# A change to a kernel

A Trainium2 kernel in raw Bass. Each change is traced through the code before it is run; then its result is given, and at the end why.

## The inputs

From the reference program:

~~~python
D_MODEL = 1024
BATCH = 1
SEQ = 1024
DEPTH = 1
DEC_BATCH = 8
DEC_SEQ = 4
PAST_LEN = 512
PAGE_SIZE = 128
N_HEADS_ATT = 8
HEAD_DIM = 64
D_ATT = N_HEADS_ATT * HEAD_DIM
D_CONV = D_MODEL - D_ATT
CONV_WIDTH = 31
Q_BLOCK = 128
D_IN = 3 * D_ATT + N_HEADS_ATT + 2 * D_CONV
PEER_HEADS = 8
PEER_N_KEYS = 128
PEER_N_EXPERTS = PEER_N_KEYS * PEER_N_KEYS
PEER_QUERY_DIM = 256
PEER_HALF = PEER_QUERY_DIM // 2
PEER_TOPK = 16
PEER_TOKEN_BLOCK = 128
EPS = 1e-6
FORGET_BIAS_INIT = 3.0
kernel_name = 'hymba_fox_conformer_peer_adaln_step'
~~~

The reference program's inputs, by name, type and shape:

~~~text
x_prompt: float32 [1, 1024, 1024]
x_sample: float32 [8, 4, 1024]
c_prompt: float32 [1, 1024]
c_sample: float32 [8, 1024]
cache_k: float32 [1, 40, 128, 8, 64]
cache_v: float32 [1, 40, 128, 8, 64]
cache_logf: float32 [1, 40, 128, 8]
state_conv: float32 [1, 8, 30, 512]
page_table: int32 [8, 4]
norm1_g: float32 [1, 1024]
norm2_g: float32 [1, 1024]
w_ada: float32 [1, 1024, 6144]
b_ada: float32 [1, 6144]
w_in: float32 [1, 1024, 2568]
b_f: float32 [1, 8]
b_glu: float32 [1, 1024]
q_norm_g: float32 [1, 64]
k_norm_g: float32 [1, 64]
conv_w: float32 [1, 31, 512]
conv_b: float32 [1, 512]
conv_ln_g: float32 [1, 512]
conv_ln_b: float32 [1, 512]
w_o: float32 [1, 1024, 1024]
peer_w_query: float32 [1, 1024, 2048]
peer_sub_keys: float32 [1, 8, 2, 128, 128]
peer_u: float32 [1, 16384, 1024]
peer_v: float32 [1, 16384, 1024]
~~~

## The kernel

This version passes the check below. Parts that the changes do not touch are left out, as marked.

~~~python
from contextlib import ExitStack
import concourse.bass as bass
from concourse import mybir
F32 = mybir.dt.float32
BF16 = mybir.dt.bfloat16
I32 = mybir.dt.int32
U32 = mybir.dt.uint32
ALU = mybir.AluOpType
ACT = mybir.ActivationFunctionType
X = mybir.AxisListType.X
P = 128
D = 1024
DC = D // P
SEQ = 1024
NB = SEQ // P
NS = 8
QS = 4
TS = NS * QS
H = 8
HD = 64
DA = H * HD
CC = 4
W = 31
# ... lines 24 to 27 left out
AUG = HD + 2
def rows(t):
    return TS if isinstance(t, int) and t == 0 else P
class Own:
    def __init__(self, eng, sem):
        self.eng, self.sem, self.base, self.n = eng, sem, 0, 0
    def start(self, base):
        self.base, self.n = base, 0
    def step(self, ins):
        ins.then_inc(self.sem, 1)
        self.n += 1
    def settle(self):
        self.eng.wait_ge(self.sem, self.base + self.n)
    def carry(self):
        self.eng.sem_inc(self.carrier, 1)
    def do(self, ins):
        self.step(ins)
        self.settle()
def condition(nc, I, S, K):
    with ExitStack() as ctx:
        sb = lambda n, s, d=F32: ctx.enter_context(nc.sbuf_tensor(n, s, d))
        sem = lambda n: ctx.enter_context(nc.semaphore(n))
# ... lines 50 to 53 left out
        gS, gate, gate_s = sb("gS", [P, 2, DC, TS]), sb("gate", [P, 2, D]), sb("gate_s", [TS, 2, D])
# ... lines 55 to 63 left out
        modT, sgT, ident = K["modT"], K["sgT"], K["ident"]
# ... lines 65 to 146 left out
def project(nc, I, O, S, K):
    with ExitStack() as ctx:
        sb = lambda n, s, d=F32: ctx.enter_context(nc.sbuf_tensor(n, s, d))
        sem = lambda n: ctx.enter_context(nc.semaphore(n))
        w_in = sb("w_in", [P, DC, DIN])
        xb = sb("xb", [P, D])
# ... lines 153 to 163 left out
        qTb = sb("qTb", [P, H, P])
        kTb = sb("kTb", [P, H, P])
        eg = sb("eg", [P, CC, P])
        uT = sb("uT", [P, CC, P])
# ... lines 168 to 175 left out
        w_sem, small_in, x_in = sem("p_w"), sem("p_small"), sem("p_x")
# ... lines 177 to 185 left out
        own_v, own_a, own_p, cst = sem("p_ownv"), sem("p_owna"), sem("p_ownp"), sem("p_cst")
        OV, OA = 17, 1
        OVN, OAN = 4, 1
        ident = K["ident"]
# ... lines 190 to 478 left out
def sampled(nc, I, O, S, K):
    NP = 4
    with ExitStack() as ctx:
        sb = lambda n, s, d=F32: ctx.enter_context(nc.sbuf_tensor(n, s, d))
        sem = lambda n: ctx.enter_context(nc.semaphore(n))
        psum = lambda n: ctx.enter_context(nc.psum_tensor(n, [P, 512], F32))
# ... lines 485 to 492 left out
        qT = sb("s_qT", [P, CC, TS])
# ... lines 494 to 511 left out
        Pm = sb("Pm", [P, 2, 512 + TS])
# ... lines 513 to 521 left out
        small_in, idx_ready, cst, own_v = sem("s_small"), sem("s_idx"), sem("s_cst"), sem("s_own")
        k_in = [sem(f"s_k{i}") for i in range(2)]
# ... lines 524 to 526 left out
        q_ready, s_done, masks_done, m_ready, e_done = sem("s_q"), sem("s_s"), sem("s_mk"), sem("s_m"), sem("s_e")
# ... lines 528 to 530 left out
        ident = K["ident"]
# ... lines 532 to 543 left out
        def _(pool):
# ... lines 545 to 567 left out
            at = lambda n: bass.IndirectOffsetOnAxis(idx[:, n:n + 1], 0)
# ... lines 569 to 577 left out
        def _(act):
# ... lines 579 to 584 left out
            def soft(g):
                act.wait_ge(m_ready, g + 1)
                act.activation(Pm[:, g, 0:512], SG[g][:, :], ACT.Exp, bias=sm[:, g, 2:3], accum_out=sm[:, g, 3:4])
                act.activation(Pm[:, g, 512:], So[:, g, :], ACT.Exp, bias=sm[:, g, 2:3],
                               accum_out=sm[:, g, 4:5]).then_inc(e_done, 1)
# ... lines 590 to 595 left out
        def _(v):
            own = Own(v, own_v)
            v.wait_ge(pt_in, 16)
            v.wait_ge(cst, 8)
            own.do(v.tensor_copy(lanef[:, :], lane[:, :]))
            v.tensor_scalar(idx[:, :], pt[:, :], float(P), lanef[:, 0:1], ALU.mult, ALU.add).then_inc(idx_ready, 1)
# ... lines 602 to 607 left out
            v.wait_ge(cst, 14)
# ... lines 609 to 615 left out
            v.sem_inc(q_ready, 1)
            def keys(n):
# ... lines 618 to 622 left out
                for c in range(0, CC, 2):
                    v.wait_ge(kt_done, CC * n + c + 1)
                    if n >= 2:
                        v.wait_ge(s_done, n - 1)
                    v.tensor_copy(KT[:, n % 2, c, :], T[c % 2][:, :]).then_inc(kt_dve, 1)
            def soft(g):
                v.wait_ge(s_done, 4 * g + 4)
# ... lines 630 to 634 left out
                v.tensor_scalar(sm[:, g, 2:3], sm[:, g, 5:6], -1.0, None, ALU.mult).then_inc(m_ready, 1)
                v.wait_ge(e_done, g + 1)
                own.do(v.tensor_tensor(sm[:, g, 6:7], sm[:, g, 3:4], sm[:, g, 4:5], ALU.add))
                own.do(v.reciprocal(sm[:, g, 7:8], sm[:, g, 6:7]))
            def weigh(g):
# ... lines 640 to 643 left out
                v.sem_inc(pt_ready, 1)
# ... lines 645 to 653 left out
            v.sem_inc(masks_ready, 1)
# ... lines 655 to 665 left out
        def _(pe):
# ... lines 667 to 676 left out
            def score(n):
                g, o = n // 4, slice(32 * (n % 4), 32 * (n % 4) + 32)
                hq = lambda a, m: a[:, m, :, :].rearrange("p h q -> p (h q)")
                pe.wait_ge(k_in[n % 2], 16 * NP * (n // 2 + 1))
# ... lines 681 to 697 left out
                pe.matmul(so, hq(L, n), later32[:, :], start=False, stop=True).then_inc(s_done, 1)
            def values(g):
                pe.wait_ge(e_done, g + 1)
                for j in range(NP):
                    pe.transpose(AT[:, j * P:(j + 1) * P], Pm[:, g, j * P:(j + 1) * P], ident[:, :])
                pe.transpose(SO[0:TS, 0:P], Pm[:, g, 512:], ident[:, :]).then_inc(pt_done, 1)
# ... lines 704 to 725 left out
NK = 128
TOP = 16
SLOTS = H * TOP
RING = 8
DG = 4
NG = SLOTS
NG_S = NG * TS // P
S_CONV = 2 * H
S_X1 = S_CONV + 12
S_ROUTE = S_X1 + 7
# ... lines 736 to 750 stand in the diff
        sem = lambda n: ctx.enter_context(nc.semaphore("t_" + n))
        psum = lambda n, w: ctx.enter_context(nc.psum_tensor(n, [P, w], F32))
        ring = sb("ring", [P, RING, 2 * D])
        w_o = sb("w_o", [P, DC, D])
        wq = [sb(f"wq{i}", [P, DC, 2 * NK]) for i in range(2)]
        subk = sb("subk", [P, H, 2, NK])
        V = sb("V", [P, NB, DA])
        kh = [sb(f"kh{i}", [AUG, SEQ]) for i in range(2)]
        qTb = sb("t_qT", [AUG, H, P])
        gate = [sb(f"gate{i}", [P, D]) for i in range(2)]
        h2n = sb("h2n", [P, D])
        h2c = sb("h2c", [P, D])
        xb = sb("t_xb", [P, D])
        Pm = sb("t_Pm", [P, SEQ])
        PTs = sb("t_PT", [P, SEQ])
        fT = sb("fT", [P, DC, P])
        win = sb("win", [P, CC, P + W - 1])
        yac = sb("yac", [P, CC, P])
        mask = sb("mask", [P, SEQ], BF16)
        cw = sb("cw", [P, CC, W])
        cv = sb("cv", [P, 3, CC])
# ... lines 772 to 778 left out
        idxn = sb("idxn", [P, SLOTS], I32)
        idxc = sb("idxc", [P, SLOTS], I32)
# ... lines 781 to 792 left out
        fold = sb("fold", [P, TS])
        io16 = sb("io16", [P, TOP])
        io16i = sb("io16i", [P, TOP], I32)
        top = sb("top", [P, H, TOP])
        SS, TT, YY = psum("SS", SEQ), psum("TT", SEQ), psum("YY", D)
        V0, M0 = psum("V0", 512), psum("M0", 512)
        once_in, cst, own_v, own_a = sem("once"), sem("cst"), sem("own_v"), sem("own_a")
# ... lines 800 to 810 stand in the diff
        ms_ready, r0_ready, att_ready, yn_ready = sem("ms"), sem("r0"), sem("att"), sem("yn")
        attT_done, ynT_done, attT_ready, z_ready, catc_ready = sem("attT"), sem("ynT"), sem("attTr"), sem("z"), sem("catc")
        wo_done, x1_ready, ss_ready, xs_ready, x1T_done = sem("wo"), sem("x1"), sem("ss"), sem("xs"), sem("x1T")
        fT_ready, h2_done, h2_ready = sem("fTr"), sem("h2d"), sem("h2")
        qd_done, qh_ready, sc_done, sc_ready = sem("qd"), sem("qh"), sem("scd"), sem("scr")
# ... lines 816 to 834 stand in the diff
                n = H * t + h
                if n >= 2:
# ... lines 837 to 926 stand in the diff
            def rsqrt(count, r, src, ln, out):
                act.wait_ge(ms_ready, count)
# ... lines 929 to 940 stand in the diff
                                       accum_out=mx[:, 2, s // 2:s // 2 + 1]).then_inc(e_done, 1)
                    else:
                        act.wait_ge(pt_done, n)
                        act.activation(PTs[:, 0:nk], TT[:, 0:nk], ACT.Copy).then_inc(pts_ready, 1)
                yl = PTs[0:r, 512:1024]
                if s == S_CONV + 1:
                    act.wait_ge(yT_done, t + 1)
                    act.activation(yl, M0[0:r, :], ACT.Identity, accum_out=stt[0:r, 0, 0:1]).then_inc(y_sum, 1)
                if s == S_CONV + 3:
# ... lines 950 to 957 stand in the diff
                    rsqrt(2 * t + 1, r, stt[0:r, 0, 3:4], stt[0:r, 0, 4:5], stt[0:r, 0, 5:6])
                if s == S_CONV + 8:
                    act.wait_ge(ynT_done, t + 1)
                    for c in range(CC):
                        own.step(act.activation(ez[:, c, 0:r], M0[:, c * P:c * P + r], ACT.Identity,
                                                scale=cv[:, 1, c:c + 1], bias=cv[:, 2, c:c + 1]))
                    own.settle()
                    act.activation(yac[:, :, 0:r], ez[:, :, 0:r], ACT.Exp, scale=-1.0).then_inc(z_ready, 1)
                if s == S_X1 + 1:
                    act.wait_ge(x1_ready, t + 1)
# ... lines 968 to 974 stand in the diff
                                           scale=sgT[:, 1, c, 0:1], bias=modT[:, 24 + c, 0:1])
# ... lines 976 to 989 stand in the diff
                    else:
                        act.activation(qh[:, :, :], made, ACT.Copy).then_inc(qh_ready, 1)
# ... lines 992 to 998 stand in the diff
                if s == S_GATE + 1:
                    act.wait_ge(sh_ready, t + 1)
# ... lines 1001 to 1007 stand in the diff
        @block.vector
        def _(v):
            own = Own(v, own_v)
            own.carrier = carrier_v
# ... lines 1012 to 1016 left out
            def taps(ks, r, rows_of, out_of):
                for k in ks:
                    for c in range(CC):
                        if k:
                            v.wait_ge(own.sem, own.base + own.n - CC + 1)
                            own.step(v.scalar_tensor_tensor(out_of(c), rows_of(c, k), cw[:, c, k:k + 1], out_of(c),
                                                            ALU.mult, ALU.add))
                        else:
# ... lines 1025 to 1031 stand in the diff
                    own.do(v.tensor_tensor(o, i, sgT[:, 1, c, 1:M].unsqueeze(2).to_broadcast([P, NS, QS]), ALU.mult))
                    own.do(v.tensor_tensor(o, o, modT[:, 24 + c, 1:M].unsqueeze(2).to_broadcast([P, NS, QS]), ALU.add))
                own.do(v.tensor_copy(fT[:, :, r:P].rearrange("p c (q t) -> p c q t", t=r),
                                     fT[:, :, 0:r].unsqueeze(2).to_broadcast([P, DC, P // r - 1, r])))
                v.sem_inc(fT_ready, 1)
            def choose(t, h):
                v.wait_ge(sc_ready, H * t + h + 1)
# ... lines 1039 to 1047 left out
                v.sem_inc(sc_free, 1)
# ... lines 1049 to 1074 left out
                    own.step(v.tensor_tensor(eq[:, g, :, :], eq[:, g, :, :],
                                             bix[:, g, :].unsqueeze(1).to_broadcast([P, TOP, TOP]), ALU.mult))
                own.settle()
# ... lines 1078 to 1117 stand in the diff
                        own.carry()
                        own.do(v.tensor_tensor_reduce(out=Pm[:, 0:nk], in0=SS[:, 0:nk], in1=mask[:, 0:nk], scale=1.0,
# ... lines 1120 to 1137 stand in the diff
                if s == S_CONV + 2:
                    v.wait_ge(y_sum, t + 1)
                    v.tensor_scalar(a[:, 1:2], a[:, 0:1], -1.0 / DA, None, ALU.mult).then_inc(nmu_ready, 1)
                if s == S_CONV + 4:
                    v.wait_ge(ssq_ready, t + 1)
                    v.tensor_scalar(a[:, 3:4], a[:, 2:3], 1.0 / DA, EPS, ALU.mult, ALU.add).then_inc(ms_ready, 1)
# ... lines 1144 to 1148 left out
                if s == S_CONV + 9:
                    v.wait_ge(z_ready, t + 1)
                    own.do(v.tensor_scalar(yac[:, :, 0:r], yac[:, :, 0:r], 1.0, None, ALU.add))
                    own.do(v.reciprocal(yac[:, :, 0:r], yac[:, :, 0:r]))
                    v.tensor_tensor(fT[:, CC:DC, 0:r], ez[:, :, 0:r], yac[:, :, 0:r], ALU.mult).then_inc(catc_ready, 1)
# ... lines 1154 to 1162 stand in the diff
                    v.wait_ge(ss_ready, t + 1)
                    v.tensor_scalar(a[:, 3:4], a[:, 2:3], 1.0 / D, EPS, ALU.mult, ALU.add).then_inc(ms_ready, 1)
                if s == S_X1 + 4:
# ... lines 1166 to 1175 stand in the diff
                                           gs[:, 0, :].unsqueeze(2).to_broadcast([P, H, TOP]), ALU.subtract))
                    v.sem_inc(sh_ready, 1)
                if s == S_GATE + 2:
                    v.wait_ge(eg_ready, t + 1)
                    own.do(v.tensor_reduce(gs[:, 0, :], gn[:, :, :], X, ALU.add))
# ... lines 1181 to 1191 stand in the diff
                else:
                    v.tensor_copy(gc[:, :], flat)
# ... lines 1194 to 1283 stand in the diff
                    for c in range(CC):
                        mm = pe.transpose(M0[:, c * P:c * P + r], Pm[0:r, 512 + c * P:512 + (c + 1) * P], ident[0:r, 0:r])
                    mm.then_inc(ynT_done, 1)
                if s in (S_CONV + 10, S_CONV + 11):
# ... lines 1288 to 1291 left out
                if s == S_X1 + 5:
# ... lines 1293 to 1295 left out
                    mm.then_inc(x1T_done, 1)
                if s == S_ROUTE:
                    pe.wait_ge(fT_ready, t + 1)
                    for c in range(DC):
                        mm = pe.transpose(TT[:, c * P:(c + 1) * P], fT[:, c, :], ident[:, :])
                    mm.then_inc(h2_done, 1)
# ... lines 1302 to 1308 stand in the diff
                    mm.then_inc(sc_done, 1)
                if S_ROUTE <= s < S_ROUTE + H:
# ... lines 1311 to 1316 left out
                    mm.then_inc(qd_done, 1)
            def project_out(g, chunks, r):
                for k in chunks:
                    mm = pe.matmul(TT[0:r, g * 512:(g + 1) * 512], fT[:, k, 0:r], w_o[:, k, g * 512:(g + 1) * 512],
# ... lines 1321 to 1329 stand in the diff
                                   ring[:, k % RING, D + g * 512:D + (g + 1) * 512],
                                   start=(k == 0), stop=(k == groups_of(e) - 1), skip_group_check=True)
                mm.then_inc(v_done, 1)
            def group(e, k):
                if k:
                    sums(e, k - 1)
# ... lines 1336 to 1361 stand in the diff
    with ExitStack() as ctx:
        K = {}
        for name, shape in (("ident", [P, P]), ("tri", [P, P]), ("ones", [P, P]), ("modT", [P, 48, M]),
                            ("sgT", [P, 2, DC, M])):
            K[name] = ctx.enter_context(nc.sbuf_tensor(name, shape, F32))
# ... lines 1367 to 1370 left out
_OUTS = [("y_prompt", (SEQ, D)), ("y_sample", (TS, D)), ("k_prompt", (SEQ, DA)), ("v_prompt", (SEQ, DA)),
# ... lines 1372 to 1375 left out
_SCRATCH = {"uT": (P, CC, W - 1 + SEQ), "uTs": (P, CC, TS), "qT": (AUG, H, SEQ), "kT": (AUG, H, SEQ),
            "qTs": (P, CC, TS), "kTs": (P, CC, TS), "attTs": (P, CC, TS), "x1": (NB + 1, P, D),
            "gate": (2, P, D), "gate_s": (2, TS, D)}
def kernel(**inputs):
# ... lines 1380 to 1400 left out
    feed, I = {}, {}
    for n, a in arrays.items():
        feed[f"{n}_dram"] = a = np.ascontiguousarray(a)
        I[n] = nc.dram_tensor(f"{n}_dram", a.shape, mybir.dt.from_np(a.dtype), kind="ExternalInput").ap()
    O = {n: nc.dram_tensor(f"{n}_dram_out", s, F32, kind="ExternalOutput").ap() for n, s in _OUTS}
    S = {n: nc.dram_tensor(f"{n}_scratch", s, F32, kind="Internal").ap() for n, s in _SCRATCH.items()}
    S["mask"] = nc.dram_tensor("mask_scratch", (P, 2 * SEQ - P), BF16, kind="Internal").ap()
# ... lines 1408 to 1410 left out
~~~

## The check

Each version is built for the chip and then run in the instruction-level simulator with its race detector on. The run must end, and the outputs must be finite and agree with the reference within bounds. A version can fail by a data race, a semaphore race, a deadlock, NaN or inf, wrong values, a read of memory that it has not written, or a refusal by the build. The simulator fills memory that was never written with NaN and refuses most reads of bytes that still belong to an earlier tile.

## Change 1, to the kernel above

~~~diff
--- before.py
+++ after.py
@@ -736,15 +736,16 @@
 S_GATE = S_ROUTE + H + 2
 STEPS = S_GATE + 3
 PLAN = [3] * 14 + [4] * 2 + [2, 1, 1, 1, 2, 2, 1, 1, 2, 2, 2, 2] + [2, 1, 1, 1, 1, 2, 2] + [2, 2] + [5] * 7 + [6] + [2, 2, 0]
-PLAN_S = [1] * 32 + [0] * (STEPS - 32)
 LOWEST = -3.0e38
-ONCE = 16 * 11
+ONCE = 16 * 8
 OA = 6
-OV0, OVT = 359, 341
-def before(e):
-    return 0 if isinstance(e, int) and e == 0 else NG * (e - 1) + NG_S
+OVT = 341
+def some(n):
+    return not isinstance(n, int) or n > 0
+def height(t):
+    return TS if isinstance(t, int) and t == NB else P
 def groups_of(e):
-    return NG_S if isinstance(e, int) and e == 0 else NG
+    return NG_S if isinstance(e, int) and e == NB else NG
 def tail(nc, I, O, S, K):
     with ExitStack() as ctx:
         sb = lambda n, s, d=F32: ctx.enter_context(nc.sbuf_tensor(n, s, d))
@@ -800,11 +801,11 @@
         g_in = [sem(f"g{i}") for i in range(RING)]
         quarter_copied = sem("quarter")
         idx_copied, dot_done, gelu_done, diag_done, v_done = (sem("idxc"), sem("dot"), sem("gelu"), sem("diag"), sem("v"))
-        carrier_v, carrier, ue_free, yg_done = sem("carrier_v"), sem("carrier"), sem("ue_free"), sem("yg")
+        carrier_v, carrier, yg_done = sem("carrier_v"), sem("carrier"), sem("yg")
         q_in, win_in, mask_in, x_in = sem("q_in"), sem("win_in"), sem("mask_in"), sem("x_in")
         k_in = [sem(f"k{i}") for i in range(2)]
         wq_in = [sem(f"wq{i}") for i in range(2)]
-        gate_in = [sem(f"gate{i}") for i in range(2)]
+        smp_in, gate_in = sem("smp"), sem("gate")
         x1_out, x1_in, y_out, m_out = sem("x1_out"), sem("x1_in"), sem("y_out"), sem("m_out")
         s_done, m_ready, e_done, pt_done, pts_ready, pv_done = (sem("s"), sem("m"), sem("e"), sem("pt"), sem("pts"), sem("pv"))
         conv_done, yT_done, y_sum, nmu_ready, ssq_ready = sem("conv"), sem("yT"), sem("ysum"), sem("nmu"), sem("ssq")
@@ -816,19 +817,17 @@
         idx_ready, sh_ready, eg_ready, route_ready, cur_ready = sem("idx"), sem("shr"), sem("eg"), sem("route"), sem("cur")
         sc_free, y_ready, st_in, stT_done, ue_ready = sem("scf"), sem("y"), sem("st_in"), sem("stT"), sem("ue")
         ident = K["ident"]
-        state = ring[0:120, 0, 0:2 * DA].rearrange("p (g c) -> p g c", g=2)
-        ue = ring[:, 1, 0:CC * NS * (W - 1 + QS)].rearrange("p (c n w) -> p c n w", c=CC, n=NS)
+        state = V[0:120, 0:2, :]
+        ue = V[:, 2:, :].rearrange("p b n -> p (b n)")[:, 0:CC * NS * (W - 1 + QS)]\
+            .rearrange("p (c n w) -> p c n w", c=CC, n=NS)
         modT, sgT = K["modT"], K["sgT"]
         block = ctx.enter_context(nc.Block())
         @block.sync
         def _(sp):
-            loads = ((w_o[:, :, :], I["w_o"].rearrange("(k p) n -> p k n", p=P)),
-                     (subk[:, :, :, :], I["subkT"]), (cw[:, :, :], I["conv_wT"]), (cv[:, :, :], I["conv_v"]),
-                     (fT[:, 0:CC, 0:TS], S["attTs"]), (ue[:, :, :, W - 1:], S["uTs"].rearrange("p c (n q) -> p c n q", n=NS)),
-                     (state, I["state_conv"].rearrange("n w c -> (n w) c").rearrange("(g p) c -> p g c", g=2)),
-                     (xb[0:TS, :], I["x_sample"]), (gate[0][0:TS, :], S["gate_s"][0]), (gate[1][0:TS, :], S["gate_s"][1]),
-                     (V[:, :, :], O["v_prompt"].rearrange("(b p) n -> p b n", p=P)))
-            for dst, src in loads[4:] + loads[:4]:
+            for dst, src in ((V[:, :, :], O["v_prompt"].rearrange("(b p) n -> p b n", p=P)),
+                             (cw[:, :, :], I["conv_wT"]), (cv[:, :, :], I["conv_v"]), (xb[:, :], I["x_prompt"][0:P, :]),
+                             (gate[0][:, :], S["gate"][0]), (gate[1][:, :], S["gate"][1]),
+                             (w_o[:, :, :], I["w_o"].rearrange("(k p) n -> p k n", p=P)), (subk[:, :, :, :], I["subkT"])):
                 sp.dma_start(dst, src).then_inc(once_in, 16)
             wqv = I["w_query"].rearrange("(k p) n -> p k n", p=P)
             def load_wq(t, h):
@@ -837,90 +836,94 @@
                     sp.wait_ge(qd_done, n - 1)
                 sp.dma_start(wq[n % 2][:, :, :], wqv[:, :, h * 2 * NK:(h + 1) * 2 * NK]).then_inc(wq_in[n % 2], 16)
             def load_k(t, h):
-                n, nk = H * (t - 1) + h, keys_of(t)
+                n, nk = H * t + h, keys_of(t)
                 if n >= 2:
                     sp.wait_ge(s_done, n - 1)
                 sp.dma_start(kh[n % 2][:, 0:nk], S["kT"][:, h, 0:nk]).then_inc(k_in[n % 2], 16)
             def prefetch(t):
-                b, nk = t - 1, keys_of(t)
-                if t >= 2:
-                    sp.wait_ge(s_done, H * (t - 1))
-                    sp.wait_ge(m_ready, H * (t - 1))
+                nk = keys_of(t)
+                if t:
+                    sp.wait_ge(s_done, H * t)
+                    sp.wait_ge(m_ready, H * t)
                     sp.wait_ge(conv_done, t)
-                sp.dma_start(qTb[:, :, :], S["qT"][:, :, b * P:(b + 1) * P]).then_inc(q_in, 16)
-                sp.dma_start(mask[:, 0:nk], S["mask"][:, SEQ - P - b * P:SEQ - P - b * P + nk]).then_inc(mask_in, 16)
-                sp.dma_start(win[:, :, :], S["uT"][:, :, b * P:b * P + P + W - 1]).then_inc(win_in, 16)
+                sp.dma_start(qTb[:, :, :], S["qT"][:, :, t * P:(t + 1) * P]).then_inc(q_in, 16)
+                sp.dma_start(mask[:, 0:nk], S["mask"][:, SEQ - P - t * P:SEQ - P - t * P + nk]).then_inc(mask_in, 16)
+                sp.dma_start(win[:, :, :], S["uT"][:, :, t * P:t * P + P + W - 1]).then_inc(win_in, 16)
                 load_k(t, 0)
                 load_k(t, 1)
+            def load_sampled():
+                sp.wait_ge(pv_done, H * NB)
+                sp.dma_start(state, I["state_conv"].rearrange("n w c -> (n w) c").rearrange("(g p) c -> p g c", g=2))\
+                    .then_inc(smp_in, 16)
+                sp.dma_start(ue[:, :, :, W - 1:], S["uTs"].rearrange("p c (n q) -> p c n q", n=NS)).then_inc(smp_in, 16)
+                sp.wait_ge(qd_done, H * NB)
+                sp.dma_start(fT[:, 0:CC, 0:TS], S["attTs"]).then_inc(smp_in, 16)
+                sp.wait_ge(x1_ready, NB)
+                sp.dma_start(gate[0][0:TS, :], S["gate_s"][0]).then_inc(smp_in, 16)
             def tail_io(t):
-                r = rows(t)
-                for h in range(2, H if t else 0):
-                    load_k(t, h)
+                r = height(t)
+                if t < NB:
+                    for h in range(2, H):
+                        load_k(t, h)
+                else:
+                    load_sampled()
                 if t:
                     sp.wait_ge(xs_ready, t)
                     sp.wait_ge(x1_out, 16 * t)
-                    sp.dma_start(xb[:, :], I["x_prompt"][(t - 1) * P:t * P, :]).then_inc(x_in, 16)
-                if t == 1:
-                    sp.dma_start(gate[0][:, :], S["gate"][0]).then_inc(gate_in[0], 16)
+                    sp.dma_start(xb[0:r, :], I["x_prompt"][t * P:(t + 1) * P, :] if t < NB else I["x_sample"])\
+                        .then_inc(x_in, 16)
                 load_wq(t, 0)
                 load_wq(t, 1)
                 sp.wait_ge(x1_ready, t + 1)
                 sp.dma_start(S["x1"][t, 0:r, :], xb[0:r, :]).then_inc(x1_out, 16)
                 if t:
-                    e = t - 1
                     sp.wait_ge(x1_out, 16 * (t + 1))
-                    sp.dma_start(PTs[0:rows(e), :], S["x1"][e, 0:rows(e), :]).then_inc(x1_in, 16)
+                    sp.dma_start(PTs[:, :], S["x1"][t - 1, :, :]).then_inc(x1_in, 16)
                 for h in range(2, H):
                     load_wq(t, h)
-                if t < NB:
+                if t < NB - 1:
                     prefetch(t + 1)
             def store_y(e):
                 sp.wait_ge(y_ready, e + 1)
-                dst = O["y_sample"] if e == 0 else O["y_prompt"][(e - 1) * P:e * P, :]
-                sp.dma_start(dst, Pm[0:rows(e), :]).then_inc(y_out, 16)
+                dst = O["y_sample"] if e == NB else O["y_prompt"][e * P:(e + 1) * P, :]
+                sp.dma_start(dst, Pm[0:height(e), :]).then_inc(y_out, 16)
+            prefetch(0)
             tail_io(0)
             for i in range(1, NB + 1):
                 tail_io(i)
                 store_y(i - 1)
-                if i == 1:
-                    sp.dma_start(gate[1][:, :], S["gate"][1]).then_inc(gate_in[1], 16)
-            sp.dma_start(PTs[:, :], S["x1"][NB, :, :]).then_inc(x1_in, 16)
+            sp.dma_start(PTs[0:TS, :], S["x1"][NB, 0:TS, :]).then_inc(x1_in, 16)
+            sp.dma_start(gate[1][0:TS, :], S["gate_s"][1]).then_inc(gate_in, 16)
             store_y(NB)
             sp.wait_ge(y_out, 16 * (NB + 1))
         @block.gpsimd
         def _(pool):
             pool.iota(io16i[:, :], [[1, TOP]], base=0, channel_multiplier=0).then_inc(cst, 1)
             def experts(e):
-                sampled_rows = isinstance(e, int)
-                pool.wait_ge(idx_ready, 8 * e + 8)
-                pool.sem_inc(carrier, 1)
+                sampled_rows = isinstance(e, int) and e == NB
                 half = SLOTS // 2
                 if sampled_rows:
-                    for q in range(P // TS):
-                        o = slice(q * TS, (q + 1) * TS)
-                        c = pool.tensor_copy(idxc[o, half:half + NG_S], idxn[o, q * NG_S:(q + 1) * NG_S])
-                        c.then_inc(quarter_copied, 1)
                     pool.wait_ge(quarter_copied, P // TS)
-                    pool.sem_inc(idx_copied, 2)
+                else:
+                    pool.wait_ge(idx_ready, 8 * e + 8)
+                pool.sem_inc(carrier, 1)
                 for k in range(groups_of(e)):
                     move = not sampled_rows and k in (0, NG // 2)
                     if move:
                         o = slice(0, half) if k == 0 else slice(half, SLOTS)
                         pool.tensor_copy(idxc[:, o], idxn[:, o]).then_inc(idx_copied, 1)
                         pool.wait_ge(idx_copied, 2 * e + (1 if k == 0 else 2))
-                    full = not sampled_rows or k >= RING
-                    if full:
-                        pool.wait_ge(v_done, before(e) + k - RING + 1)
-                    elif k == 0:
-                        pool.wait_ge(ue_free, 1)
-                    if move or full:
+                    n = NG * e + k
+                    if some(n - RING + 1):
+                        pool.wait_ge(v_done, n - RING + 1)
+                    if move or some(n - RING + 1):
                         pool.sem_inc(carrier, 1)
-                    at = half + k if sampled_rows else k
                     pool.indirect_dma_start(ring[:, k % RING, :], None, I["experts"],
-                                            bass.IndirectOffsetOnAxis(idxc[:, at:at + 1], 0)).then_inc(g_in[k % RING], 16)
+                                            bass.IndirectOffsetOnAxis(idxc[:, k:k + 1], 0)).then_inc(g_in[k % RING], 16)
             experts(0)
-            with pool.Fori(1, NB + 1) as e:
+            with pool.Fori(1, NB) as e:
                 experts(e)
+            experts(NB)
         @block.scalar
         def _(act):
             own = Own(act, own_a)
@@ -929,12 +932,12 @@
                 own.do(act.activation(ln, src, ACT.Ln))
                 act.activation(out, ln, ACT.Exp, scale=-0.5).then_inc(r0_ready, 1)
             def step(s, t, nk):
-                r = rows(t)
-                first = isinstance(t, int) and t == 0
+                r = height(t)
+                smp = r == TS
                 if s == 0:
                     own.start(OA * t)
-                if s < 2 * H and not first:
-                    n = H * (t - 1) + s // 2 + 1
+                if s < 2 * H and not smp:
+                    n = H * t + s // 2 + 1
                     if s % 2 == 0:
                         act.wait_ge(m_ready, n)
                         act.activation(Pm[:, 0:nk], Pm[:, 0:nk], ACT.Exp, bias=mx[:, 1, s // 2:s // 2 + 1],
@@ -950,8 +953,8 @@
                     act.wait_ge(nmu_ready, t + 1)
                     act.activation(PTs[0:r, 0:512], yl, ACT.Square, bias=stt[0:r, 0, 1:2],
                                    accum_out=stt[0:r, 0, 2:3]).then_inc(ssq_ready, 1)
-                    if not first:
-                        act.wait_ge(attT_done, t)
+                    if not smp:
+                        act.wait_ge(attT_done, t + 1)
                         act.activation(fT[:, 0:CC, :], SS[:, 0:512].rearrange("p (c t) -> p c t", c=CC),
                                        ACT.Copy).then_inc(attT_ready, 1)
                 if s == S_CONV + 5:
@@ -968,7 +971,7 @@
                     act.activation(Pm[0:r, :], xb[0:r, :], ACT.Square, accum_out=stt[0:r, 1, 2:3]).then_inc(ss_ready, 1)
                 if s == S_X1 + 3:
                     rsqrt(2 * t + 2, r, stt[0:r, 1, 3:4], stt[0:r, 1, 4:5], stt[0:r, 1, 5:6])
-                if s == S_X1 + 6 and not first:
+                if s == S_X1 + 6 and not smp:
                     act.wait_ge(x1T_done, t + 1)
                     for c in range(DC):
                         a = act.activation(fT[:, c, :], SS[:, c * P:(c + 1) * P], ACT.Identity,
@@ -976,14 +979,14 @@
                     a.then_inc(fT_ready, 1)
                 if s == S_ROUTE + 1:
                     act.wait_ge(h2_done, t + 1)
-                    if not first:
+                    if some(t):
                         act.wait_ge(cur_ready, t)
                     act.activation(h2n[:, :], TT[:, :], ACT.Copy).then_inc(h2_ready, 1)
                 if S_ROUTE <= s < S_ROUTE + H:
                     h = s - S_ROUTE
                     act.wait_ge(qd_done, H * t + h + 1)
                     made = M0[:, 0:2 * P].rearrange("p (g t) -> p g t", g=2)
-                    if first:
+                    if smp:
                         act.activation(qh[:, :, :].rearrange("p g (q t) -> p g q t", t=TS),
                                        made[:, :, 0:TS].unsqueeze(2).to_broadcast([P, 2, P // TS, TS]),
                                        ACT.Copy).then_inc(qh_ready, 1)
@@ -992,7 +995,7 @@
                 if S_ROUTE + 1 <= s < S_ROUTE + 1 + H:
                     h = s - S_ROUTE - 1
                     act.wait_ge(sc_done, H * t + h + 1)
-                    if not first or h:
+                    if some(t) or h:
                         act.wait_ge(sc_free, H * t + h)
                     act.activation(sc[:, :, :].rearrange("p g k -> p (g k)"), V0[:, 0:2 * NK],
                                    ACT.Copy).then_inc(sc_ready, 1)
@@ -1001,7 +1004,7 @@
                     act.activation(gn[:, :, :], top[:, :, :], ACT.Exp).then_inc(eg_ready, 1)
                     assert own.n == OA, own.n
             def gelu(e, k):
-                act.wait_ge(dot_done, before(e) + k + 1)
+                act.wait_ge(dot_done, NG * e + k + 1)
                 a = k % RING
                 act.activation(ga[:, a:a + 1], act8[:, a:a + 1], ACT.Gelu).then_inc(gelu_done, 1)
             iterate(act, step, gelu, lambda e: None, lambda e: None, prologue=lambda: act.wait_ge(once_in, ONCE))
@@ -1025,7 +1028,7 @@
                             own.step(v.tensor_scalar(out_of(c), rows_of(c, k), cw[:, c, 0:1], cv[:, 0, c:c + 1],
                                                      ALU.mult, ALU.add))
             def modulate(r):
-                v.wait_ge(x1T_done, 1)
+                v.wait_ge(x1T_done, NB + 1)
                 for c in range(DC):
                     o = fT[:, c, 0:r].rearrange("p (n q) -> p n q", n=NS)
                     i = SS[:, c * P:c * P + r].rearrange("p (n q) -> p n q", n=NS)
@@ -1078,40 +1081,36 @@
                 for g in range(2):
                     own.step(v.tensor_reduce(ss[:, g, :], eq[:, g, :, :], X, ALU.add))
                 own.settle()
-                if h == 0 and not (isinstance(t, int) and t == 0):
+                if h == 0 and some(t):
                     v.wait_ge(idx_copied, 2 * t)
                 v.scalar_tensor_tensor(idxn[:, h * TOP:(h + 1) * TOP], ss[:, 0, :], float(NK), ss[:, 1, :],
                                        ALU.mult, ALU.add).then_inc(idx_ready, 1)
             def step(s, t, nk):
-                r = rows(t)
-                first = isinstance(t, int) and t == 0
+                r = height(t)
+                smp = r == TS
                 if s == 0:
-                    own.start(0 if first else OV0 + OVT * (t - 1))
-                    if first:
-                        v.wait_ge(cst, 1)
-                        own.do(v.tensor_copy(io16[:, :], io16i[:, :]))
-                        own.do(v.tensor_reduce(fold[:, :], ident[:, :].rearrange("p (q t) -> p t q", t=TS), X, ALU.add))
-                        v.wait_ge(stT_done, 1)
-                        for g in range(2):
-                            src = (SS, TT)[g][:, 0:CC * 120].rearrange("p (c n w) -> p c n w", c=CC, n=4)
-                            for c in range(CC):
-                                own.step(v.tensor_copy(ue[:, c, 4 * g:4 * g + 4, 0:W - 1], src[:, c, :, :]))
-                        own.settle()
-                        taps(range(W), r, lambda c, k: ue[:, c, :, k:k + QS],
-                             lambda c: yac[:, c, 0:TS].rearrange("p (n q) -> p n q", n=NS))
-                        own.settle()
-                        v.sem_inc(conv_done, 1)
-                        v.sem_inc(ue_free, 1)
-                if s < 2 * H and not first:
+                    own.start(OVT * t)
+                    if some(t - 1):
+                        v.wait_ge(y_out, 16 * (t - 1))
+                if smp and s == 1:
+                    v.wait_ge(stT_done, 1)
+                    for g in range(2):
+                        src = (SS, TT)[g][:, 0:CC * 120].rearrange("p (c n w) -> p c n w", c=CC, n=4)
+                        for c in range(CC):
+                            own.step(v.tensor_copy(ue[:, c, 4 * g:4 * g + 4, 0:W - 1], src[:, c, :, :]))
+                    own.settle()
+                if smp and 2 <= s < S_CONV:
+                    taps(range(W * (s - 2) // (S_CONV - 2), W * (s - 1) // (S_CONV - 2)), r,
+                         lambda c, k: ue[:, c, :, k:k + QS],
+                         lambda c: yac[:, c, 0:TS].rearrange("p (n q) -> p n q", n=NS))
+                if s < 2 * H and not smp:
                     h = s // 2
                     if s == 0:
-                        v.wait_ge(win_in, 16 * t)
+                        v.wait_ge(win_in, 16 * (t + 1))
                     if s % 2 == 0:
-                        n = H * (t - 1) + h + 1
+                        n = H * t + h + 1
                         if s == 0:
-                            v.wait_ge(mask_in, 16 * t)
-                            if not isinstance(t, int) or t > 1:
-                                v.wait_ge(y_out, 16 * (t - 1))
+                            v.wait_ge(mask_in, 16 * (t + 1))
                         else:
                             v.wait_ge(pt_done, n - 1)
                         v.wait_ge(s_done, n)
@@ -1120,18 +1119,18 @@
                                                       scalar=LOWEST, op0=ALU.add, op1=ALU.max,
                                                       accum_out=mx[:, 0, h:h + 1]))
                         v.tensor_scalar(mx[:, 1, h:h + 1], mx[:, 0, h:h + 1], -1.0, None, ALU.mult).then_inc(m_ready, 1)
-                    if s == 0:
+                    if s == 0 and some(t):
                         v.wait_ge(z_ready, t)
                     taps([k for k in (2 * s, 2 * s + 1) if k < W], r, lambda c, k: win[:, c, k:k + P],
                          lambda c: yac[:, c, :])
-                    if s == 2 * H - 1:
-                        own.settle()
-                        v.sem_inc(conv_done, 1)
+                if s == S_CONV - 1:
+                    own.settle()
+                    v.sem_inc(conv_done, 1)
                 a = stt[0:r, 0, :]
-                if s == S_CONV + 1 and not first:
-                    v.wait_ge(e_done, H * t)
+                if s == S_CONV + 1 and not smp:
+                    v.wait_ge(e_done, H * t + H)
                     own.do(v.reciprocal(rl[:, :], mx[:, 2, :]))
-                    v.wait_ge(pv_done, H * t)
+                    v.wait_ge(pv_done, H * t + H)
                     v.tensor_tensor(Pm[:, 0:DA].rearrange("p (h d) -> p h d", h=H),
                                     V0[:, :].rearrange("p (h d) -> p h d", h=H),
                                     rl[:, :].unsqueeze(2).to_broadcast([P, H, HD]), ALU.mult).then_inc(att_ready, 1)
@@ -1154,9 +1153,10 @@
                 a = stt[0:r, 1, :]
                 if s == S_X1:
                     v.wait_ge(wo_done, t + 1)
-                    if not first:
+                    if some(t):
                         v.wait_ge(x_in, 16 * t)
-                        v.wait_ge(gate_in[0], 16)
+                    if smp:
+                        v.wait_ge(smp_in, 64)
                     own.do(v.tensor_tensor(PTs[0:r, :], TT[0:r, :], gate[0][0:r, :], ALU.mult))
                     v.tensor_tensor(xb[0:r, :], xb[0:r, :], PTs[0:r, :], ALU.add).then_inc(x1_ready, 1)
                 if s == S_X1 + 2:
@@ -1166,10 +1166,16 @@
                     v.wait_ge(r0_ready, 2 * t + 2)
                     newton(a[:, 3:4], a[:, 5:6], a[:, 6:7], a[:, 7:8], a[:, 4:5])
                     v.tensor_scalar(Pm[0:r, :], xb[0:r, :], a[:, 4:5], None, ALU.mult).then_inc(xs_ready, 1)
-                if s == S_X1 + 6 and first:
+                if s == S_X1 + 6 and smp:
                     modulate(r)
                 if S_ROUTE + 2 <= s < S_ROUTE + 2 + H:
                     choose(t, s - S_ROUTE - 2)
+                if s == S_GATE and smp:
+                    v.wait_ge(idx_ready, 8 * t + 8)
+                    v.wait_ge(v_done, NG * (t - 1) + NG // 2)
+                    for q in range(P // TS):
+                        o = slice(q * TS, (q + 1) * TS)
+                        v.tensor_copy(idxc[o, 0:NG_S], idxn[o, q * NG_S:(q + 1) * NG_S]).then_inc(quarter_copied, 1)
                 if s == S_GATE:
                     own.do(v.tensor_copy(gs[:, 0, :], top[:, :, 0]))
                     own.do(v.tensor_tensor(top[:, :, :], top[:, :, :],
@@ -1181,11 +1187,11 @@
                     own.do(v.reciprocal(gs[:, 1, :], gs[:, 0, :]))
                     own.do(v.tensor_tensor(gn[:, :, :], gn[:, :, :],
                                            gs[:, 1, :].unsqueeze(2).to_broadcast([P, H, TOP]), ALU.mult))
-                    assert own.n == (OV0 if first else OVT), own.n
+                    assert smp or own.n == OVT, own.n
             def begin(e):
                 v.wait_ge(h2_ready, e + 1)
                 flat = gn[:, :, :].rearrange("p h k -> p (h k)")
-                if isinstance(e, int) and e == 0:
+                if isinstance(e, int) and e == NB:
                     for q in range(P // TS):
                         o = slice(q * TS, (q + 1) * TS)
                         v.tensor_copy(gc[o, 0:NG_S], flat[o, q * NG_S:(q + 1) * NG_S])
@@ -1194,90 +1200,100 @@
                 v.tensor_copy(h2c[:, :], h2n[:, :]).then_inc(cur_ready, 1)
                 v.wait_ge(cur_ready, e + 1)
             def diag(e, k):
-                n = before(e) + k
-                folded = isinstance(e, int) and e == 0
+                n = NG * e + k
+                folded = isinstance(e, int) and e == NB
                 v.wait_ge(gelu_done, n + 1)
-                if not folded or k >= DG:
+                if some(n - DG + 1):
                     v.wait_ge(v_done, n - DG + 1)
                 v.tensor_scalar(dg[:, k % DG, 0:TS] if folded else dg[:, k % DG, :], fold[:, :] if folded else ident[:, :],
                                 ga[:, k % RING:k % RING + 1], gc[:, k:k + 1], ALU.mult, ALU.mult).then_inc(diag_done, 1)
             def group(e, k):
                 u = ring[:, k % RING, 0:D]
-                v.wait_ge(g_in[k % RING], 16 * ((before(e) + k - k % RING) // RING + 1) if isinstance(e, int)
-                          else 16 * (NG // RING * (e - 1) + (NG_S + k) // RING + 1))
+                v.wait_ge(g_in[k % RING], 16 * (NG // RING * e + k // RING + 1))
                 v.tensor_tensor_reduce(out=u, in0=u, in1=h2c[:, :], scale=1.0, scalar=0.0, op0=ALU.mult,
                                        op1=ALU.add, accum_out=act8[:, k % RING:k % RING + 1]).then_inc(dot_done, 1)
                 if k:
                     diag(e, k - 1)
             def end(e):
-                r = rows(e)
+                r = height(e)
                 diag(e, groups_of(e) - 1)
-                v.wait_ge(v_done, before(e) + groups_of(e))
+                v.wait_ge(v_done, NG * e + groups_of(e))
                 v.wait_ge(x1_in, 16 * (e + 1))
-                if not isinstance(e, int) or e > 0:
-                    v.wait_ge(gate_in[1], 16)
+                if r == TS:
+                    v.wait_ge(gate_in, 16)
                 v.tensor_tensor(Pm[0:r, :], YY[0:r, :], gate[1][0:r, :], ALU.mult).then_inc(yg_done, 1)
                 v.wait_ge(yg_done, e + 1)
                 v.tensor_tensor(Pm[0:r, :], Pm[0:r, :], PTs[0:r, :], ALU.add).then_inc(y_ready, 1)
-            iterate(v, step, group, begin, end, prologue=lambda: v.wait_ge(once_in, ONCE))
+            def prologue():
+                v.wait_ge(once_in, ONCE)
+                v.wait_ge(cst, 1)
+                v.tensor_copy(io16[:, :], io16i[:, :]).then_inc(cst, 1)
+                v.tensor_reduce(fold[:, :], ident[:, :].rearrange("p (q t) -> p t q", t=TS), X, ALU.add).then_inc(cst, 1)
+                v.wait_ge(cst, 3)
+            iterate(v, step, group, begin, end, prologue)
         @block.tensor
         def _(pe):
             def weigh(h, t, nk):
-                n = H * (t - 1) + h + 1
+                n = H * t + h + 1
                 pe.wait_ge(pts_ready, n)
                 for b in range(nk // P):
                     mm = pe.matmul(V0[:, h * HD:(h + 1) * HD], PTs[:, b * P:(b + 1) * P], V[:, b, h * HD:(h + 1) * HD],
                                    start=(b == 0), stop=(b == nk // P - 1))
                 mm.then_inc(pv_done, 1)
             def step(s, t, nk):
-                r = rows(t)
-                first = isinstance(t, int) and t == 0
-                if s == 0 and first:
+                r = height(t)
+                smp = r == TS
+                if s == 0 and smp:
+                    pe.wait_ge(smp_in, 64)
+                    pe.wait_ge(fT_ready, t)
+                    pe.wait_ge(h2_ready, t)
                     for g in range(2):
                         for c in range(CC):
                             mm = pe.transpose((SS, TT)[g][:, c * 120:(c + 1) * 120], state[:, g, c * P:(c + 1) * P],
                                               ident[0:120, 0:120])
                     mm.then_inc(stT_done, 1)
-                if s < 2 * H and not first:
+                if s < 2 * H and not smp:
                     h = s // 2
-                    n = H * (t - 1) + h + 1
+                    n = H * t + h + 1
                     if s % 2 == 0:
                         if h:
                             weigh(h - 1, t, nk)
                             pe.wait_ge(m_ready, n - 1)
                         else:
-                            pe.wait_ge(q_in, 16 * t)
-                            pe.wait_ge(fT_ready, t)
-                            pe.wait_ge(sc_ready, H * t)
-                        pe.wait_ge(k_in[h % 2], 64 * (t - 1) + 16 * (h // 2 + 1))
-                        for b in range(nk // 512):
-                            mm = pe.matmul(SS[:, b * 512:(b + 1) * 512], qTb[:, h, :], kh[h % 2][:, b * 512:(b + 1) * 512],
+                            pe.wait_ge(q_in, 16 * (t + 1))
+                            if some(t):
+                                pe.wait_ge(fT_ready, t)
+                                pe.wait_ge(sc_ready, H * t)
+                        pe.wait_ge(k_in[h % 2], 64 * t + 16 * (h // 2 + 1))
+                        for b in range(0, nk, 512):
+                            o = slice(b, min(b + 512, nk))
+                            mm = pe.matmul(SS[:, o], qTb[:, h, :], kh[h % 2][:, o],
                                            start=True, stop=True)
                         mm.then_inc(s_done, 1)
                     else:
                         pe.wait_ge(e_done, n)
-                        if h == 0:
+                        if h == 0 and some(t):
                             pe.wait_ge(h2_ready, t)
                         for b in range(nk // P):
                             mm = pe.transpose(TT[:, b * P:(b + 1) * P], Pm[:, b * P:(b + 1) * P], ident[:, :])
                         mm.then_inc(pt_done, 1)
                 if s == S_CONV:
-                    if not first:
+                    if not smp:
                         weigh(H - 1, t, nk)
                     pe.wait_ge(conv_done, t + 1)
-                    if not first:
+                    if some(t):
                         pe.wait_ge(qh_ready, H * t)
                     for c in range(CC):
                         mm = pe.transpose(M0[0:r, c * P:(c + 1) * P], yac[:, c, 0:r], ident[:, :])
                     mm.then_inc(yT_done, 1)
-                if s == S_CONV + 2 and not first:
-                    pe.wait_ge(att_ready, t)
+                if s == S_CONV + 2 and not smp:
+                    pe.wait_ge(att_ready, t + 1)
                     for c in range(CC):
                         mm = pe.transpose(SS[:, c * P:(c + 1) * P], Pm[:, c * P:(c + 1) * P], ident[:, :])
                     mm.then_inc(attT_done, 1)
                 if s in (S_CONV + 4, S_CONV + 5):
-                    if not first:
-                        pe.wait_ge(attT_ready, t)
+                    if not smp:
+                        pe.wait_ge(attT_ready, t + 1)
                     project_out(s - S_CONV - 4, range(CC), r)
                 if s == S_CONV + 7:
                     pe.wait_ge(yn_ready, t + 1)
@@ -1302,7 +1318,7 @@
                 if S_ROUTE + 1 <= s < S_ROUTE + 1 + H:
                     h = s - S_ROUTE - 1
                     pe.wait_ge(qh_ready, H * t + h + 1)
-                    if not first or h:
+                    if some(t) or h:
                         pe.wait_ge(sc_ready, H * t + h)
                     for g in range(2):
                         mm = pe.matmul(V0[:, g * NK:(g + 1) * NK], qh[:, g, :], subk[:, h, g, :], start=True, stop=True)
@@ -1321,9 +1337,9 @@
                                    start=(k == 0), stop=(k == DC - 1), skip_group_check=True)
                 return mm
             def sums(e, k):
-                w = rows(e)
-                pe.wait_ge(diag_done, before(e) + k + 1)
-                if k == 0 and (not isinstance(e, int) or e > 0):
+                w = height(e)
+                pe.wait_ge(diag_done, NG * e + k + 1)
+                if k == 0 and some(e):
                     pe.wait_ge(y_ready, e)
                 for g in range(2):
                     mm = pe.matmul(YY[0:w, g * 512:(g + 1) * 512], dg[:, k % DG, 0:w],
@@ -1336,26 +1352,27 @@
             iterate(pe, step, group, lambda e: None, lambda e: sums(e, groups_of(e) - 1),
                     prologue=lambda: pe.wait_ge(once_in, ONCE))
 def keys_of(t):
-    return SEQ // 2 if t <= NB // 2 else SEQ
+    return P if t == 0 else SEQ // 2 if t < NB // 2 else SEQ
 def iterate(eng, step, group, begin, end, prologue):
-    def both(t, nk, plan):
+    def both(t, nk):
         begin(t - 1)
         for s in range(STEPS):
             step(s, t, nk)
-            for k in range(sum(plan[:s]), sum(plan[:s + 1])):
+            for k in range(sum(PLAN[:s]), sum(PLAN[:s + 1])):
                 group(t - 1, k)
         end(t - 1)
-    assert sum(PLAN) == NG and sum(PLAN_S) == NG_S and len(PLAN) == len(PLAN_S) == STEPS
+    assert sum(PLAN) == NG and len(PLAN) == STEPS
     prologue()
     for s in range(STEPS):
-        step(s, 0, 0)
-    both(1, SEQ // 2, PLAN_S)
-    with eng.Fori(2, NB // 2 + 1) as t:
-        both(t, SEQ // 2, PLAN)
-    with eng.Fori(NB // 2 + 1, NB + 1) as t:
-        both(t, SEQ, PLAN)
+        step(s, 0, keys_of(0))
+    both(1, keys_of(1))
+    with eng.Fori(2, NB // 2) as t:
+        both(t, SEQ // 2)
+    with eng.Fori(NB // 2, NB) as t:
+        both(t, SEQ)
+    both(NB, 0)
     begin(NB)
-    for k in range(NG):
+    for k in range(NG_S):
         group(NB, k)
     end(NB)
 def build(nc, I, O, S):
~~~

### Trace

1. The hunks in order.
 - Constants: `PLAN_S`, `OV0` and `before` go. `some` and `height` arrive. `ONCE` becomes 128. The sampled block moves from index 0 to index `NB` = 8.
 - Semaphores: `ue_free` and the `gate_in` pair go. `smp_in` and a single `gate_in` arrive.
 - Views: `state` and `ue` move from `ring` to `V`.
 - Sync: new once loads, `prefetch(0)`, `load_sampled`, shifted indices, late loads of `gate[0]`, `gate[1]` and `PTs`.
 - Pool: `n = NG * e + k`, and `experts(NB)` reads `idxc[:, 0:32]`.
 - Scalar: `smp` replaces `first`, and counts shift by one block.
 - Vector: sampled convolution spread over s = 1..15, `y_out` wait moved, `idxc` quarter copies moved here, constants moved to `prologue`.
 - Tensor: sampled transposes of `state` at t = 8, first score of 128 keys.
 - `keys_of` and `iterate`: blocks 0, 1, Fori 2..3, Fori 4..7, 8, then 32 groups.

2. Once loads. The tuple holds V, cw, cv, xb, gate[0], gate[1], w_o and subk, which is 8, and 16 * 8 = 128 = `ONCE`. The other loads that block 0 reads come from `prefetch(0)`, `load_k` and `load_wq`.

3. Key counts. `keys_of` gives 128 at t = 0, 512 at 1..3 and 1024 at 4..7. Block t needs (t+1)*128 keys, at most 512 for t = 3, so each range is enough. Fori(2,4) passes 512 and Fori(4,8) passes 1024, which agrees with the sync queue. At t = 0, `slice(0, min(512, 128))` reads exactly the loaded `kh` columns, and the mask load is `[:, 896:1024]` of 1920 columns.

4. K ring. `k_in[h % 2]` receives four loads a block, and the wait is `64 * t + 16 * (h // 2 + 1)`: 16 at t = 0, h = 0, and 512 at t = 7, h = 6. Load n waits `s_done >= n - 1`, the last use of its slot. No early count can satisfy a wait.

5. Can the sync queue deadlock? tail_io(0) waits for block 0 only. prefetch(1) wants `s_done` 8, `m_ready` 8 and `conv_done` 1, all from block 0. store_y(0) wants `y_ready` 1 from the end of both(1), after tail_io(1) has issued all it needs. At i = 7, store_y(6) needs `y_ready` 7 from both(7). Then load_sampled wants `pv_done` 64, `qd_done` 64 and `x1_ready` 8, all from t = 7. The vector wait at s = 0, `y_out` 16*(t-1), is 112 at t = 8, covering store_y(6), already reachable. No cycle.

6. Overwriting V. `state` is V[0:120, 0:2, :], and `ue` needs 4*8*34 = 1088 of the 3072 elements in V[:, 2:, :]. V's readers are the `weigh` matmuls, and the last one raises `pv_done` to 64, which is waited for first. The Trainium skill says matmuls complete in program order. `smp_in` totals 4 * 16 = 64, and `pe.wait_ge(smp_in, 64)` asks for the full total, so no partial completion can pass it. The vector queue sees `ue` through `stT_done`.

7. `fT[:, 0:CC, 0:TS]` is reloaded after `qd_done` 64. The earlier readers, the h2 transposes and query matmuls of t = 7, precede that increment on the tensor engine. The scalar writes reached it through `fT_ready`. `gate[0]` is overwritten after `x1_ready` 8, and its reader was settled before the add that raises that count.

8. SS and TT at t = 8. The transposes write columns 0:480, inside one bank each. SS was last read for `fT_ready` 8 and TT for `h2_ready` 8, both waited for. TT is next written in `project_out`, after `conv_done` 9, which follows the vector reads. No two engines meet in a bank.

9. Sampled taps. s = 2 runs k = 0..1 (31*1//14 = 2), s = 9 runs 15..16, and s = 15 runs 28..30. All 31 are covered once. The wait `own.base + own.n - CC + 1` covers tap k - 1 of the same c; only dot and diag work lies between, which does not touch `own`. Base 341*8 = 2728 matches eight blocks of `OVT`. The settle and `conv_done` sit at S_CONV - 1 = 15, after the taps; the prompt's s was also 15, so 341 is unchanged. The missing `z_ready` wait in the sampled block closes on block 7's own wait at S_CONV + 9.

10. Are V0, TT and M0 safe at t = 0, where guards vanish? V0 is now filled by `weigh` at t = 0, then rewritten by scores with no `sc_ready` wait at h = 0. Its reader raises `att_ready`, and the tensor queue waits `att_ready` 1 at S_CONV + 2. TT's reader is covered by `pts_ready` inside `weigh`. M0 has no reader before the first yT transpose.

11. Expert ring. At e = 0, k = 7 gives n-7 = 0, no wait; k = 8 waits `v_done` 1. At e = 8 the first wait is 1017. `g_in` at e = 8, k = 0 asks 16*129 after 128 earlier gathers per slot, which is right. The diagonal ring waits n-3, first taking effect at k = 4.

12. `idxc` for the samples: could vector copies overwrite columns a gather still reads? PLAN sums to 42, 50, 69, 79, 83, 118, 124, 128, so 124 groups precede S_GATE = 45. `v.wait_ge(v_done, NG * (t - 1) + NG // 2)` is 960, so gathers 0..63 of e = 7 are consumed. It is also reachable, since the tensor queue issued that sum long before. Pool's own `idxc` copies are known through `idx_copied` 16 in `choose(8, 0)`. Pool waits for all four `quarter_copied`, then `carrier`. `idxn` is complete at `idx_ready` 72, and each quarter starts at a multiple of 32 on both sides. `begin(8)` lays out `gc` in the same order.

13. Prologue: `cst` goes 1 from the iota, then 2 and 3 on the vector queue, and 3 is waited for before use.

14. Output end. PTs for x1[8] and `gate[1]` load after store_y(7)'s wait on `y_ready` 8, behind their last readers; `x1_out` 144 was waited for. `x1_in` reaches 144 = 16*9. YY's restart waits `y_ready` 8. Does end(8) write Pm while store_y(7) still reads it? No `y_out` wait covers this. The Trainium skill denies completion order within a queue, so the `x1_in` and `gate_in` waits do not strictly prove the store is over. The old final `end(NB)` had the same shape behind `x1_in`. The new distance is 32 gather groups instead of 128, still about 1 MiB each against a store of 512 KiB. This remains a small residual risk.

15. `fT_ready` gets its ninth increment from the vector queue, after eight from scalar. The vector work at t = 8 follows `stT_done`, whose producer waited `fT_ready` 8, so the increments are ordered. `modulate` waits `x1T_done` 9.

16. Weighing it up: every count shifted consistently, and no certain fault was met. The riskiest new access is the vector write of `idxc` under pool's gathers, closed by the `v_done` 960 wait. The loads over V close on `pv_done` 64. The left-out lines of `choose` and the query matmul cannot be examined. The residual doubt is store_y(7) of Pm, for which end(8) does not wait, which would appear as a data race. The forecast is a pass.

Verdict before the run: it passes the check (chance of passing: 84 in 100).

### Result

The version passed the check.

## Why change 1 passed

A near version failed with a data race:

~~~text
RaceCondition: Serialization hazard (Pool instruction with Q7 core 2 reading SBUF partitions 32-47 then Pool instruction with Q7 core 0 reading SBUF partitions 32-47): the earlier instruction completes at semaphore $187 >= 2048 and engine Pool has only waited for $187 >= 2032 when the current instruction issues; two Q7 cores both reading, or both writing, the same 16 SBUF partitions at the same time can corrupt data and hang the Pool engine (seen on trn2 hardware). Make the Pool engine wait for the earlier instruction's completion before it issues the current one.
Earlier instruction:
[cut]
~~~

From that version to this one:

~~~diff
--- before.py
+++ after.py
@@ -903,14 +903,9 @@
                 sampled_rows = isinstance(e, int) and e == NB
                 half = SLOTS // 2
-                pool.wait_ge(idx_ready, 8 * e + 8)
                 if sampled_rows:
-                    for q in range(P // TS):
-                        o = slice(q * TS, (q + 1) * TS)
-                        if q == 0:
-                            pool.sem_inc(carrier, 1)
-                        pool.tensor_copy(idxc[o, 0:NG_S], idxn[o, q * NG_S:(q + 1) * NG_S]).then_inc(quarter_copied, 1)
                     pool.wait_ge(quarter_copied, P // TS)
                 else:
-                    pool.sem_inc(carrier, 1)
+                    pool.wait_ge(idx_ready, 8 * e + 8)
+                pool.sem_inc(carrier, 1)
                 for k in range(groups_of(e)):
                     move = not sampled_rows and k in (0, NG // 2)
@@ -1176,4 +1171,10 @@
                 if S_ROUTE + 2 <= s < S_ROUTE + 2 + H:
                     choose(t, s - S_ROUTE - 2)
+                if s == S_GATE and smp:
+                    v.wait_ge(idx_ready, 8 * t + 8)
+                    v.wait_ge(v_done, NG * (t - 1) + NG // 2)
+                    for q in range(P // TS):
+                        o = slice(q * TS, (q + 1) * TS)
+                        v.tensor_copy(idxc[o, 0:NG_S], idxn[o, q * NG_S:(q + 1) * NG_S]).then_inc(quarter_copied, 1)
                 if s == S_GATE:
                     own.do(v.tensor_copy(gs[:, 0, :], top[:, :, 0]))
~~~

The easiest place to break is the regrouping of sample indices for `experts(NB)`. In the near version Pool ran `pool.tensor_copy(idxc[o, 0:NG_S], idxn[o, ...])` with `o` starting at 32 for q = 1. There Q7 core 0 reads partitions 32-47, while core 2 of an earlier Pool instruction may still read them. The earlier one is likely a gather of e = 7. After it a slot's `g_in` stands at 16 * 128 = 2048. Pool's last `v_done` wait, 1016, does not prove gathers 1017 to 1023, so their slots are known only to 2032.

This version does the quarter copies with `v.tensor_copy` on Vector, so no Pool copy starts at partition 32. Pool only executes `pool.wait_ge(quarter_copied, P // TS)`, and its remaining printed copies, `idxc[:, o]` from `idxn[:, o]`, start at partition 0. The move needs its own ordering: `v.wait_ge(idx_ready, 8 * t + 8)` gives 72. `v.wait_ge(v_done, NG * (t - 1) + NG // 2)` gives 960, so gathers 0..63 of e = 7, the readers of the left half, are finished before columns 0:32 change.

The trace in hindsight. The forecast was right. Step 12 decided it: `v_done` 960 and `quarter_copied` order the Vector copies on both sides. No step asked about Q7 cores meeting on shifted partitions, the hazard that the placement on Vector avoids.

Step 14 is false: "The Trainium skill denies completion order within a queue, so the `x1_in` and `gate_in` waits do not strictly prove the store is over." For a store that only reads Pm, the DMA page says a later completed descriptor on the same engine and queue means the earlier one has finished reading. The 32-row loads and the 128-row store each use k = 16 engines. The detector also reported nothing there; the chip is not run.

Step 7 leaned partly on left-out query matmul lines.

To carry over. When Pool copies on partition slices that do not start at 0 follow other Pool instructions or gathers, check that Pool has waited for those to complete. If the copies move to another engine, check that its waits cover every gather still reading the overwritten columns.
